# A change to a kernel

A Trainium2 kernel in raw Bass. Each change is traced through the code before it is run; then its result is given, and at the end why.

## The inputs

From the reference program:

~~~python
D_MODEL = 1024
BATCH = 1
SEQ = 256
DEPTH = 2
CTX_LEN = 256
GRID_W = 64
EPS = 1e-6
MLA_HEADS = 4
MLA_Q_RANK = 256
MLA_KV_RANK = 128
MLA_NOPE = 64
MLA_ROPE = 32
MLA_V = 64
ROPE_BASE = 10000.0
Q_BLOCK = 128
NA_HEADS = 4
NA_DIM = 64
NA_KR = 8
NA_KC = 16
ML_HEADS = 4
ML_QK = 64
ML_V = 128
ML_CHUNK = 128
N_EXPERTS = 16
D_EXPERT = 1024
EC_FACTOR = 2
MLA_W = MLA_HEADS * MLA_V
NA_W = NA_HEADS * NA_DIM
ML_W = ML_HEADS * ML_V
IN_SIZES = (MLA_Q_RANK, MLA_KV_RANK, MLA_ROPE,
            NA_W, NA_W, NA_W,
            ML_HEADS * ML_QK, ML_HEADS * ML_QK, ML_W, ML_W, 4 * ML_HEADS,
            3 * D_MODEL)
D_IN = sum(IN_SIZES)
kernel_name = 'hybrid_mla_natten_mlstm_ecmoe_diffusion'
_drawn_inputs = setup_inputs
def setup_inputs(seed: int = 0) -> dict:
    key = jax.random.key(seed)
    ks = iter(jax.random.split(key, 32))
    nrm = lambda shape, scale: jax.random.normal(next(ks), shape, jnp.float32) * scale
    L, D = DEPTH, D_MODEL
    f_bias = jnp.linspace(3.0, 6.0, ML_HEADS)
    gate_base = jnp.concatenate([jnp.zeros(ML_HEADS), f_bias, jnp.zeros(ML_HEADS), f_bias])
    return {
        'x': nrm((BATCH, SEQ, D), 1.0),
        'c': nrm((BATCH, D), 1.0),
        'ctx': nrm((BATCH, CTX_LEN, D), 1.0),
        'c_ctx': nrm((D,), 1.0),
        'w_mod': nrm((L, D, 6 * D), 0.5 * D ** -0.5),
        'b_mod': nrm((L, 6 * D), 0.02),
        'g_pre1': 1.0 + nrm((L, D), 0.02),
        'g_post1': 1.0 + nrm((L, D), 0.02),
        'g_pre2': 1.0 + nrm((L, D), 0.02),
        'g_post2': 1.0 + nrm((L, D), 0.02),
        'w_in': nrm((L, D, D_IN), D ** -0.5),
        'g_q': 1.0 + nrm((L, MLA_Q_RANK), 0.02),
        'g_kv': 1.0 + nrm((L, MLA_KV_RANK), 0.02),
        'w_uq': nrm((L, MLA_Q_RANK, MLA_HEADS, MLA_NOPE + MLA_ROPE), MLA_Q_RANK ** -0.5),
        'w_ukv': nrm((L, MLA_KV_RANK, MLA_HEADS, MLA_NOPE + MLA_V), MLA_KV_RANK ** -0.5),
        'rpb': nrm((L, NA_HEADS, 2 * NA_KR - 1, 2 * NA_KC - 1), 0.1),
        'b_ml_gates': gate_base + nrm((L, 4 * ML_HEADS), 0.1),
        'g_ml': 1.0 + nrm((L, ML_W), 0.02),
        'w_br_mla': nrm((L, MLA_W, D), MLA_W ** -0.5),
        'w_br_na': nrm((L, NA_W, D), NA_W ** -0.5),
        'w_br_ml': nrm((L, ML_W, D), ML_W ** -0.5),
        'w_out': nrm((L, D, D), D ** -0.5),
        'w_router': nrm((L, D, N_EXPERTS), D ** -0.5),
        'w_e1': nrm((L, N_EXPERTS, D, D_EXPERT), D ** -0.5),
        'w_e3': nrm((L, N_EXPERTS, D, D_EXPERT), D ** -0.5),
        'w_e2': nrm((L, N_EXPERTS, D_EXPERT, D), D_EXPERT ** -0.5),
    }
def setup_inputs(seed=0):
    import zlib
    import numpy as np
    out = dict(_drawn_inputs(seed))
    spreads = {}
    factors = {'g_post2': 3.091, 'g_q': 7.716, 'g_kv': 2.715, 'rpb': 5.281}
    for name, (base, spread) in spreads.items():
        noise = np.random.default_rng([zlib.crc32(name.encode()), seed]).standard_normal(out[name].shape)
        drawn = base * np.exp(spread * noise) if base else spread * noise
        out[name] = jnp.asarray(drawn.astype(out[name].dtype))
    for name, factor in factors.items():
        out[name] = (out[name] * factor).astype(out[name].dtype)
    return out
~~~

## The kernel

This version passes the check below. Parts that the changes do not touch are left out, as marked.

~~~python
from contextlib import ExitStack
import numpy as np
import concourse.bass as bass
from concourse import mybir
F32 = mybir.dt.float32
ALU = mybir.AluOpType
ACT = mybir.ActivationFunctionType
AX = mybir.AxisListType
P = 128
D = 1024
KD = D // P
CTX = 256
SEQ = 256
T = CTX + SEQ
EPS = 1e-6
NEG = -1e30
GRID_W = 64
HEADS = 4
# ... lines 19 to 21 left out
QK = NOPE + ROPE
NA_KR, NA_KC = 8, 16
RPB_R, RPB_C = 2 * NA_KR - 1, 2 * NA_KC - 1
# ... lines 25 to 29 left out
SLOT = 2048
BLK = SLOT // KD
C_CQ, C_CKV, C_NQ, C_NK, C_NV = 0, 256, 416, 672, 928
C_MQ, C_MK, C_MV, C_MO, C_MG, C_BG = 1184, 1440, 1696, 2208, 2720, 2736
MOD_GROUPS = [(l, g) for l in range(2) for g in range(3)]
# ... lines 35 to 49 left out
        self.tq = slice(self.t0, T)
# ... lines 51 to 73 left out
def before(name, l):
    return LAYER0[name] * l
SUMMED = [{2: 6, 3: 15}, {5: 6}]
# ... lines 77 to 88 stand in the diff
    loads += [("in", layer, c, BLK) for c in (C_CQ, C_MO, C_MO + BLK)]
    loads += [("in", layer, C_BG + m * D, BLK) for m in range(3)]
    loads += [("branch", layer, jp) for jp in range(2)]
    for jp in range(KD // 2):
        for m in range(3):
            if jp:
                loads += [("in", layer, C_BG + m * D + jp * BLK, BLK)]
            step = 3 * jp + m
            for u in (2 * step - 1, 2 * step):
                loads += [("mod", *MOD_GROUPS[o], k) for o, k in mods_summed(layer, u)]
        if 1 <= jp < KD // 2 - 1:
            loads += [("branch", layer, jp + 1)]
    loads += [("out", layer, nb) for nb in range(D // BLK)]
    return loads
def ring_loads(layer):
    return [w for w in weight_loads(layer) if w[0] != "branch"]
PROJECTIONS = ["gate_parts", "mq0", "gate_rows", "mq1", "mk0", "mk1", *(f"mv{h}{t}" for h in range(2) for t in range(4)),
# ... lines 106 to 116 stand in the diff
        else:
            b = turn % 4
            turn += 1
        same = [i for i, c in enumerate(PROJECTION_BANK) if c == b]
        BANK_USED_BY.append(same[-1] if same else None)
# ... lines 122 to 129 stand in the diff
for _e in range(N_EXP + 1):
    if _e < N_EXP:
        EXPERT_LOADS += [(_e, m, q) for m in range(2) for q in range(4)]
# ... lines 133 to 168 left out
    order = [(w, None) for w in weight_loads(l)]
# ... lines 170 to 172 left out
    ring = [e for e in experts if e[1] not in SPARE[l]]
# ... lines 174 to 181 left out
def backbone(nc, x, c, ctx, c_ctx, w_mod, b_mod, g_pre1, g_post1, g_pre2, g_post2, w_in, g_q, g_kv, w_uq, w_ukv,
             rpb, b_ml_gates, g_ml, w_br_mla, w_br_na, w_br_ml, w_out, w_router, w_e1, w_e3, w_e2, rope, out):
    with ExitStack() as stack:
# ... lines 185 to 187 left out
        def sem(name):
            if name not in sems:
                sems[name] = stack.enter_context(nc.semaphore(name))
            return sems[name]
        layers = [Layer(0), Layer(1)]
        X = sb("X", 4, D)
        ring = sb("ring", SLOTS, SLOT)
        held = sb("held", SLOT)
        rows = sb("rows", 7, 512)
        mod_tmp, b_row, g_row = (rows[:, i, :] for i in (4, 5, 6))
# ... lines 198 to 214 left out
        cT = sb("cT", KD, 32)
        modT = sb("modT", 2, 3, 4, 4, 2)
        bml = sb("bml", 2)
        one_add = sb("one_add", 3)
# ... lines 219 to 224 left out
        def view(at, *dims):
            n = int(np.prod(dims))
            assert at + n <= ARENA, (at, dims)
            v = arena[:, at:at + n]
            if len(dims) == 1:
                return v
            names = "abcde"[:len(dims)]
            return v.rearrange(f"p ({' '.join(names)}) -> p {' '.join(names)}",
                               **{k: d for k, d in zip(names, dims)})
# ... lines 234 to 239 stand in the diff
        aT = {"mla": view(6144, 2, T), "na": view(7168, 2, T)}
        mq = view(8192, 2, T)
        mk = view(9216, 2, T)
# ... lines 243 to 263 left out
        nq = view(18448, 2, T)
        nk = view(19472, 2, T)
        nv = view(20496, 4, HEADS * 64)
# ... lines 267 to 312 left out
        ps = stack.enter_context(nc.psum_tensor("ps", [P, 8, 512], F32))
        COL_C, COL_GQ, COL_GKV, COL_GML = 0, 16, 20, 22
        def mod_col(l, vec, k, s):
            return modT[:, l, vec // 2, k % 4, 2 * (vec % 2) + k // 4, s:s + 1]
        SH1, SC1, GT1, SH2, SC2, GT2 = range(6)
# ... lines 318 to 322 left out
        def w_slot(n):
            s = SLOT_OF[n]
            return spare_slots[s] if isinstance(s, str) else ring[:, s, :]
# ... lines 326 to 328 left out
        used = sem("weights_used")
# ... lines 330 to 332 left out
        def _(sp):
            for s, src in ((1, x), (0, ctx)):
                sp.dma_start(X[:, 2 * s:2 * s + 2, :], src.rearrange("a (c p) d -> p (a c) d", p=P)).then_inc(sem("x_loaded"), 16)
            sp.dma_start(vrow[0:8, :], c.rearrange("a (k p) -> (a k) p", p=P)).then_inc(small, 16)
            sp.dma_start(vrow[8:16, :], c_ctx.rearrange("(k p) -> k p", p=P)).then_inc(small, 16)
            sp.dma_start(vrow[16:20, :], g_q.rearrange("l (k p) -> (l k) p", p=P)).then_inc(small, 16)
            sp.dma_start(vrow[20:22, :], g_kv).then_inc(small, 16)
            sp.dma_start(vrow[22:30, :], g_ml.rearrange("l (k p) -> (l k) p", p=P)).then_inc(small, 16)
            sp.dma_start(rope_t[64:96, :, :], rope).then_inc(small, 16)
            def spare_free(l, name):
                if name[:3] == "mix" and name[3:].isdigit():
                    sp.wait_ge(sem("mg_branch"), before("mg_branch", l) + 24)
                    if l == 0:
                        sp.wait_ge(sem("mod_part"), 3 * KD + 4 + int(name[3:]) + 1)
                elif name == "held":
                    if l:
                        sp.wait_ge(used, expert_load(0, *EXPERT_LOADS[26]) + 1)
                    else:
                        sp.wait_ge(sem("mg_branch"), 24)
                elif name == "ctx_rows":
                    sp.wait_ge(sem("h1_tr"), 2 * 2)
                elif name == "mixer_consts":
                    sp.wait_ge(sem("roped"), before("roped", l) + 1)
                    sp.wait_ge(sem("proj_ready"), pj_index(l, "v3") + 1)
                elif name == "old_rows":
                    sp.wait_ge(sem("mod_tr"), 6)
                elif name == "ya0":
                    if l:
                        sp.wait_ge(sem("merged"), before("merged", l) + KD)
                    else:
                        sp.wait_ge(sem("x_post1"), 2)
                elif name in ("ya1", "gains"):
                    sp.wait_ge(sem("x_post1"), before("x_post1", l) + layers[l].nt)
                elif name == "yg":
                    sp.wait_ge(sem("n2_rstd"), before("n2_rstd", l) + layers[l].nt)
                    sp.wait_ge(sem("mod_summed"), 4)
                elif name == "xst1":
                    sp.wait_ge(sem("logit_parts"), before("logit_parts", l) + 2)
                else:
                    sp.wait_ge(sem("wo_ready"), before("wo_ready", l) + 4 * layers[l].nt)
            def load(n, dst, src):
                if isinstance(SLOT_OF[n], str):
                    spare_free(0 if n < BASE[1] else 1, SLOT_OF[n])
                elif PREVIOUS[n] is not None:
                    sp.wait_ge(used, PREVIOUS[n] + 1)
                sp.dma_start(dst, src).then_inc(landed(n), 16)
            for l in range(2):
                n_ring, n_expert = BASE[l], BASE[l] + len(ring_loads(l))
                for (kind, lw, *a), j in issue_order(l):
                    if kind == "mod4":
                        sp.wait_ge(sem("mg_branch"), 24)
                        if a[0] >= 4:
                            sp.wait_ge(sem("mod_part"), 3 * KD + a[0] - 3)
# ... lines 386 to 390 left out
                    if kind == "branch":
                        jp = a[0]
                        if jp < 2:
                            sp.wait_ge(sem("attn_score"), before("attn_score", l) + len(layers[l].units) // 2 + 1)
                        else:
                            sp.wait_ge(sem("mg_branch"), before("mg_branch", l) + 6 * (jp - 1))
                        cols = slice(jp * BLK, (jp + 1) * BLK)
# ... lines 398 to 402 left out
                    if kind == "max":
                        L, half = layers[l], a[0]
                        if half == 0:
                            sp.wait_ge(sem("rows_ready"), before("rows_ready", l) + 1)
                            for d in range(2):
                                dst = maxima[l].rearrange("(h d) t -> d h t", d=2)[d][:, L.tq]
                                sp.dma_start(dst, R3[32 * d:32 * d + HEADS, 2, L.tq]).then_inc(sem("maxima_stored"), 16)
                            sp.wait_ge(sem("maxima_stored"), 32 * (l + 1))
# ... lines 411 to 416 stand in the diff
                        load(n, w_slot(n)[:, 0:KD * a[1]].rearrange("p (k n) -> p k n", k=KD),
                             w_in[lw, :, a[0]:a[0] + a[1]].rearrange("(k p) n -> p k n", p=P))
                    elif kind == "out":
                        load(n, w_slot(n).rearrange("p (k n) -> p k n", k=KD),
                             w_out[lw, :, a[0] * BLK:(a[0] + 1) * BLK].rearrange("(k p) n -> p k n", p=P))
                    else:
                        e, m, q = a
                        load(n, w_slot(n), (w_e1, w_e3, w_e2)[m][l, e].rearrange("(q p k) n -> q p (k n)", q=4, p=P)[q])
                    if j is None:
                        n_ring += 1
            for s in range(2):
                sp.wait_ge(sem("x_post2"), before("x_post2", 1) + s + 1)
                sp.dma_start(out[0, s * P:(s + 1) * P, :], X[:, 2 + s, :]).then_inc(sem("out_stored"), 16)
            sp.wait_ge(sem("out_stored"), 32)
        @block.gpsimd
        def _(pool):
            done = [0]
            def own(ins):
                done[0] += 1
                ins.then_inc(sem("pool_own"), 1)
                pool.wait_ge(sem("pool_own"), done[0])
# ... lines 438 to 449 left out
            def mod_rows_load(o):
                l, g = MOD_GROUPS[o]
                if o:
                    pool.wait_ge(sem("mod_row"), o)
# ... lines 454 to 468 left out
            def mod_rows_wait():
                pool.wait_ge(sem("mod_rows_loaded"), rows_loaded[0])
                pool.nop().then_inc(sem("mod_rows_ready"), 1)
# ... lines 472 to 537 left out
            def rel_bias(l):
                pool.wait_ge(sem("sc_ready"), before("sc_ready", l) + HEADS)
                for r in range(2):
                    for h in range(HEADS):
                        at = ((l * HEADS + h) * RPB_R + NA_KR - 1 - 2 - r) * RPB_C + NA_KC - GRID_W
                        src = bass.AP(rpb.tensor, at, [[1, GRID_W], [RPB_C, 6], [1, GRID_W]])
# ... lines 544 to 572 left out
            def token_sums():
                pool.wait_ge(sem("n1_lat"), KD)
                pool.wait_ge(sem("n1_ctx"), KD)
                own(pool.tensor_tensor(S1, A21, A22, ALU.add))
                own(subtract(S2, S1, A11))
                pool.wait_ge(sem("proj_ready"), pj_index(0, "q3") + 1)
                own(subtract(S3, A11, A21))
                pool.wait_ge(sem("proj_ready"), pj_index(0, "gate5") + 1)
                own(subtract(S4, A12, S2))
                pool.nop().then_inc(sem("token_sums"), 1)
            def weight_sums(n):
                load = gate_block(n)
                B11, B12, B21, B22 = quarters(w_slot(load))
                pool.wait_ge(landed(load), 16 * USE[load])
                if n:
                    pool.wait_ge(sem("products"), 7 * (n - 1) + 1 + PRODUCTS.index("P5"))
                subtract(T1, B12, B11).then_inc(sem("weight_sums"), 1)
                pool.wait_ge(sem("weight_sums"), 4 * n + 1)
                if n:
                    pool.wait_ge(sem("products"), 7 * (n - 1) + 1 + PRODUCTS.index("P6"))
                subtract(T2, B22, T1).then_inc(sem("weight_sums"), 1)
                pool.wait_ge(sem("weight_sums"), 4 * n + 2)
                if n:
                    pool.wait_ge(sem("products"), 7 * (n - 1) + 1 + PRODUCTS.index("P4"))
# ... lines 597 to 605 left out
            def router_weights(l):
                pool.wait_ge(sem("mg_branch"), before("mg_branch", l) + 24)
                pool.wait_ge(sem("router_loaded"), 64 * (l + 1))
                pool.wait_ge(sem("mod_col"), 6 if l else 3)
                pool.wait_ge(sem("proj_ready"), pj_index(l, "q3") + 1)
# ... lines 611 to 618 left out
            for l, L in enumerate(layers):
# ... lines 620 to 627 left out
                for g in range(GROUPS):
# ... lines 629 to 638 left out
                    if g == 0:
                        pool.wait_ge(used, expert_load(l, 3, 0, 3) + 1 if l else expert_load(l, 2, 0, 3) + 1)
# ... lines 641 to 647 left out
        def _(pe):
            taken = [0]
            def next_slot():
                n = taken[0]
                taken[0] += 1
                pe.wait_ge(landed(n), 16 * USE[n])
                return w_slot(n)
            def transpose(o, i, n):
                return pe.transpose(o, i, ident[0:n, 0:n])
# ... lines 657 to 667 stand in the diff
                if mods:
                    o, k = mods[-1]
                    pe.wait_ge(sem("mod_part"), KD * (o - 1) + k + 1)
                taken[0] += len(mods)
                return len(mods)
            def mod_sum(o, acc):
                pe.wait_ge(sem("mod_part"), KD * o)
                pe.wait_ge(sem("mod_row"), o)
                streams = mod_streams(o)
                for s in streams:
                    for j in range(4):
                        mm = pe.matmul(ps[32 * j:32 * j + 32, 6, :], pick[:, s, :], acc[s][:, 512 * j:512 * j + 512],
                                       start=s == streams[0], stop=s == 1, skip_group_check=True)
                mm.then_inc(sem("mod_summed"), 1)
            def merge_mods(l, u):
                if l == 0 and u == 7:
                    mod_turn(1)
                for o, first in SUMMED[l].items():
                    if u == first + KD:
# ... lines 687 to 692 stand in the diff
                pe.wait_ge(sem("mod_row"), o + 1)
                if o:
                    pe.wait_ge(sem("mod_col"), o)
                for b in range(4):
                    cols = slice(128 * b, 128 * b + 128) if g == 0 else paired(b)
                    mm = transpose(ps[:, 7, 128 * b:128 * b + 128], src[:, cols], P)
                mm.then_inc(sem("mod_tr"), 1)
# ... lines 700 to 708 left out
            pj = [0]
# ... lines 710 to 716 left out
            def project(l, name, o, pairs, release=False):
# ... lines 718 to 722 left out
                for k, (a, b) in enumerate(pairs):
                    mm = pe.matmul(o(ps[:, PROJECTION_BANK[i], :]), a, b, start=k == 0, stop=k == len(pairs) - 1)
                    if k == 0 and slot_done[0]:
                        mm.then_inc(used, slot_done[0])
                        slot_done[0] = 0
                mm.then_inc(sem("proj_ready"), 1)
                slot_done[0] += release
            def blk(w, n=BLK):
                return w[:, 0:KD * n].rearrange("p (k n) -> p k n", k=KD)
            def feature_major(l, name, w, j, tok, release):
                project(l, name, lambda b: b[:, tok],
                        [(w[:, k, j * P:(j + 1) * P], hT[:, k, tok]) for k in range(KD)], release)
            def token_major(l, name, w, t, release):
                project(l, name, lambda b: b[:, 0:BLK],
                        [(hT[:, k, t * P:(t + 1) * P], w[:, k, :]) for k in range(KD)], release)
            for l, L in enumerate(layers):
                tq = L.tq
                if l == 0:
                    pe.wait_ge(sem("ident_ready"), 1)
# ... lines 742 to 753 stand in the diff
                        for k in range(KD):
                            mm = pe.matmul(ps[:, post_bank(t) + k // 4, k % 4 * P:(k % 4 + 1) * P], X[:, t, k * P:(k + 1) * P],
                                           diag[:, t, :], start=True, stop=True)
                            if k % 4 == 3:
                                mm.then_inc(sem("h1_tr"), 1)
# ... lines 759 to 773 stand in the diff
                    pj[0] += 1
                    if BANK_USED_BY[i] is not None:
                        pe.wait_ge(sem("proj_taken"), BANK_USED_BY[i] + 1)
                    for k in range(KD):
                        b = k % 4
# ... lines 779 to 799 stand in the diff
                for r in range(2):
                    for t in range(4):
                        mm = transpose(ps[:, 4, 256 * r + 64 * t:256 * r + 64 * t + 64],
                                       R3[0:64, r, t * P:(t + 1) * P], 64)
                mm.then_inc(sem("rows_tr"), 1)
                for half in range(2):
                    w = blk(next_slot())
# ... lines 807 to 812 left out
                pe.wait_ge(sem("proj_taken"), pj[0])
# ... lines 814 to 892 left out
                    .then_inc(sem("proj_ready"), 1)
# ... lines 894 to 926 left out
                def score(i):
                    kind, h, t = L.units[i]
# ... lines 929 to 937 left out
                def turn(i):
                    kind, h, t = L.units[i]
# ... lines 940 to 946 left out
                def values(i):
                    kind, h, t = L.units[i]
# ... lines 949 to 972 left out
                            mm.then_inc(sem("proj_ready"), 1)
# ... lines 974 to 981 left out
                            pe.wait_ge(sem("mod_row"), 2)
# ... lines 983 to 999 left out
                def branch_product(u, wb):
                    jp, m, half = u // 6, u // 2 % 3, u % 2
                    cols = slice(half * P, (half + 1) * P)
                    k0, src = ((0, aT["mla"]), (2, aT["na"]), (4, mT))[m]
# ... lines 1004 to 1103 left out
                        pe.wait_ge(sem("mod_col"), 6 if l else 4)
# ... lines 1105 to 1155 left out
                    pe.wait_ge(sem("mod_row"), 4)
                    for j in range(4):
                        mm = pe.matmul(ps[32 * j:32 * j + 32, 6, :], pick[:, 1, :], mod4_acc[j], start=True, stop=True)
                    mm.then_inc(sem("mod_summed"), 1)
# ... lines 1160 to 1180 left out
                            pe.wait_ge(sem("mod_row"), 5)
# ... lines 1182 to 1280 left out
                            pe.wait_ge(sem("mod_col"), 5)
# ... lines 1282 to 1306 left out
        def _(act):
            done = [0]
            def own(ins):
                done[0] += 1
                ins.then_inc(sem("act_own"), 1)
                act.wait_ge(sem("act_own"), done[0])
            def copy(o, i):
                return act.activation(o, i, ACT.Copy)
# ... lines 1315 to 1319 left out
            def mod_cols(o):
                l, g = MOD_GROUPS[o]
                act.wait_ge(sem("mod_tr"), o + 1)
                src = ps[:, 7, :].rearrange("p (b j r) -> p b j r", b=4, r=32)[:, :, :, 0:2]
                copy(modT[:, l, g, :, :, :], src).then_inc(sem("mod_col"), 1)
# ... lines 1325 to 1327 left out
            def h1_bank(t, b):
                act.wait_ge(sem("h1_tr"), 2 * t + b + 1)
                s_ = t // 2
                for i in range(4):
                    k = 4 * b + i
                    ins = act.activation(hT[:, k, t * P:(t + 1) * P], ps[:, post_bank(t) + b, i * P:(i + 1) * P], ACT.Identity,
                                         bias=mod_col(1, SH1, k, s_), scale=mod_col(1, SC1, k, s_))
                ins.then_inc(sem("h1_act"), 1)
            pj = [0]
            def bank(l, name):
                i = pj_index(l, name)
                assert i == pj[0]
                pj[0] += 1
                act.wait_ge(sem("proj_ready"), i + 1)
                return ps[:, PROJECTION_BANK[i], :]
            def took(ins):
                ins.then_inc(sem("proj_taken"), 1)
            def took_plain(o, i, func=ACT.Copy, scale=1.0):
                took(act.activation(o, i, func, scale=scale))
# ... lines 1347 to 1355 left out
            for l, L in enumerate(layers):
                tq, nt = L.tq, L.nt
                if l == 0:
                    act.wait_ge(sem("x_loaded"), 32)
                    for t in range(4):
                        norm_stat(1, t, junk1)
# ... lines 1362 to 1379 stand in the diff
                    took_plain(mq[:, 0, tq], bank(l, "mq0")[:, tq])
                act.wait_ge(sem("bml_loaded"), 128)
                b = bank(l, "gate_rows")
                for p0, row in ((0, rI), (64, rF)):
                    act.activation(row[p0:p0 + 32, :], b[p0:p0 + 32, :], ACT.Identity, bias=bml[p0:p0 + 32, l:l + 1])
                    ins = act.activation(row[p0 + 32:p0 + 64, :].rearrange("p (s t) -> p s t", s=2)[:, :, ::-1],
                                         b[p0 + 32:p0 + 64, :].rearrange("p (s t) -> p s t", s=2), ACT.Identity,
                                         bias=bml[p0 + 32:p0 + 64, l:l + 1])
                took(ins)
# ... lines 1389 to 1397 stand in the diff
                    .then_inc(sem("cols_ready"), 1)
                for half in range(2):
                    for t in range(4):
                        took_plain(mv1[:, t, 2 * half:2 * half + 2, 0:ML_V],
                                   bank(l, f"mv{half}{t}")[:, 0:256].rearrange("p (h v) -> p h v", h=2))
# ... lines 1403 to 1436 left out
                for j, (name, n_) in ((1, ("ckv_sum", P)), (0, ("cq_sum", Q_RANK))):
                    b = bank(l, name)
                    cols = tq if j == 0 else slice(0, T)
# ... lines 1440 to 1443 left out
                scale = float(np.float32(QK) ** np.float32(-0.5))
# ... lines 1445 to 1459 left out
                def pt_copy(i):
# ... lines 1461 to 1464 left out
                    copy(PT[i % 2][:, 0:n_], ps[:, 2 + i % 2, 0:n_]).then_inc(sem("attn_pt"), 1)
# ... lines 1466 to 1491 left out
                for u in range(24):
                    if l:
# ... lines 1494 to 1497 left out
                        src = early[u] if u < 6 else ps[:, u % 3, :]
                        dst = sg_m[u % 3]
                    elif u < 6:
                        if u >= 4:
                            act.wait_ge(sem("mg_used"), u - 2)
                        src, dst = early[u], sg_w[u % 4]
                    else:
# ... lines 1505 to 1508 left out
                        src = dst = sg_w[u % 4]
# ... lines 1510 to 1544 left out
                def parts_taken(js, n):
                    cols = slice(L.chunks[js[0]] * P, (L.chunks[js[-1]] + 1) * P)
# ... lines 1547 to 1587 left out
                for e in range(N_EXP + 1):
                    if e < N_EXP:
                        act.wait_ge(used, expert_load(l, e, 0, 3) + 1)
# ... lines 1591 to 1593 left out
                    if e:
                        act.wait_ge(sem("hid_tr"), before("hid_tr", l) + e)
                        copy(hidTs[l][:, 0:NW], ps[:, 2, 0:NW]).then_inc(sem("hidT_ready"), 1)
                    if e == N_EXP:
                        act.wait_ge(used, expert_load(l, N_EXP - 1, 2, 3) + 1)
# ... lines 1599 to 1640 left out
        def _(dve):
            done = [0]
            def own(ins):
# ... lines 1644 to 1656 stand in the diff
                                         op0=ALU.add, op1=ALU.mult).then_inc(sem("mod_row"), 1)
            def mod_part(o, k):
                lw = 1 if o == 5 else 0
                n = BASE[lw] + ring_loads(lw).index(("mod", *MOD_GROUPS[o], k))
# ... lines 1661 to 1665 left out
                if k == 0 and o > 1:
                    dve.wait_ge(sem("mod_summed"), o - 1)
# ... lines 1668 to 1674 left out
            def mod4_part(k):
# ... lines 1676 to 1679 left out
                for j in range(4):
                    cols = slice(512 * j, 512 * j + 512)
# ... lines 1682 to 1702 left out
            for l, L in enumerate(layers):
                tq, nt = L.tq, L.nt
                if l == 0:
                    for t in range(4):
                        norm_rows(t)
# ... lines 1708 to 1720 stand in the diff
                dve.wait_ge(sem("proj_taken"), pj_index(l, "gate_rows") + 1)
                fg = slice(64, 128)
                dve.scalar_tensor_tensor(out=rA[fg, :], in0=rF[fg, :], scalar=-1.0, in1=rF[fg, :],
# ... lines 1724 to 1748 left out
                def exponents(u):
# ... lines 1750 to 1755 left out
                    for s in range(4):
# ... lines 1757 to 1759 left out
                        dve.scalar_tensor_tensor(out=E[u % 2][:, s, t0 * P:t1 * P], in0=nm[:, t0 * P - L.t0:t1 * P - L.t0],
                                                 scalar=gcol[:, s, r:r + 1], in1=mask[:, m:m + (t1 - t0) * P],
                                                 op0=ALU.add, op1=ALU.min).then_inc(sem("e1_ready"), 1)
# ... lines 1763 to 1851 left out
                def row_max(i):
                    kind, h, t = L.units[i]
# ... lines 1854 to 1868 left out
                def head(i):
                    kind, h, t = L.units[i]
# ... lines 1871 to 1957 left out
                def post1(j, t):
# ... lines 1959 to 1961 left out
                    for nb in range(4):
                        o = 4 * j + nb
                        cols = slice(nb * BLK, (nb + 1) * BLK)
# ... lines 1965 to 2016 left out
                    dve.wait_ge(sem("mod_summed"), 4)
# ... lines 2018 to 2054 left out
                def scatter_add(g):
                    for o in range(NB_):
# ... lines 2057 to 2059 left out
                        dve.tensor_tensor(y, y, ps[:, 4 + o % 4, :], ALU.add).then_inc(sem("ya_added"), 1)
                gathered_lat(0)
                for e in range(N_EXP + 1):
# ... lines 2063 to 2069 left out
                    if e < N_EXP:
                        dve.wait_ge(sem("silu"), before("silu", l) + e + 1)
                        dve.wait_ge(used, expert_load(l, e, 1, 3) + 1)
                        dve.tensor_tensor(hids[l][:, 0:NW], sghs[l][:, 0:NW], ps[:, 1, 0:NW], ALU.mult)\
                            .then_inc(sem("hid_ready"), 1)
                    if e:
                        ee = (e - 1) % GROUP
                        dve.wait_ge(used, expert_load(l, e - 1, 2, 3) + 1)
# ... lines 2078 to 2089 left out
                def residual(j):
                    t = L.chunks[j]
                    dve.wait_ge(sem("post2_rstd"), before("post2_rstd", l) + j + 1)
                    dve.scalar_tensor_tensor(out=X[:, t, :], in0=Ya[:, t, :], scalar=stat[:, 40 + t:41 + t], in1=X[:, t, :],
                                             op0=ALU.mult, op1=ALU.add).then_inc(sem("x_post2"), 1)
# ... lines 2095 to 2097 left out
                if l == 0:
# ... lines 2099 to 2105 left out
                    h1_bank(0, 0)
                    h1_bank(0, 1)
                    h1_bank(1, 0)
# ... lines 2109 to 2116 stand in the diff
    return (4, 6, 0, 2)[t]
def turned_bank(L, j):
    return ((2, 6) if L.nt == 2 else (4, 6, 0, 4))[j]
# ... lines 2120 to 2122 left out
    si, c2, half = o // 4, (o // 2) % 2, o % 2
# ... lines 2124 to 2127 left out
    order = [(b, si) for b in range(2) for si in range(L.ns)] if g == 0 else [(b, si) for si in reversed(range(L.ns)) for b in range(2)]
# ... lines 2129 to 2154 left out
def kernel(**inputs):
# ... lines 2156 to 2161 left out
    for name in _INS:
        a = _np.ascontiguousarray(inputs[name])
        arrays[f"in_{name}_dram"] = a
        args.append(nc.dram_tensor(f"in_{name}_dram", a.shape, _mybir.dt.from_np(a.dtype), kind="ExternalInput").ap())
    a = rope_table()
    arrays["rope_dram"] = a
    args.append(nc.dram_tensor("rope_dram", a.shape, _mybir.dt.from_np(a.dtype), kind="ExternalInput").ap())
    args.append(nc.dram_tensor("out_0_dram", (1, SEQ, D), _mybir.dt.from_np(_np.dtype("float32")), kind="ExternalOutput").ap())
# ... lines 2170 to 2172 left out
~~~

## The check

Each version is built for the chip and then run in the instruction-level simulator with its race detector on. The run must end, and the outputs must be finite and agree with the reference within bounds. A version can fail by a data race, a semaphore race, a deadlock, NaN or inf, wrong values, a read of memory that it has not written, or a refusal by the build. The simulator fills memory that was never written with NaN and refuses most reads of bytes that still belong to an earlier tile.

## Change 1, to the kernel above

~~~diff
--- before.py
+++ after.py
@@ -77,12 +77,16 @@
 FIRST_SUMMED = [(0, 1), (2,), (3,), (4, 5), (6, 7), (), ()]
 def mods_summed(l, u):
     return [(o, u - first) for o, first in SUMMED[l].items() if first <= u < first + KD]
+HALVES = ((0, 1, 4, 5), (2, 3, 6, 7))
+FIRST_FEATURES = HALVES[0] + HALVES[1]
+FIRST_DONE = ("first_", "")
 def weight_loads(layer):
-    loads = [("mod", *MOD_GROUPS[0], k) for k in range(KD)] if layer == 0 else []
+    loads = [("modcols", q, j) for q in range(2) for j in range(4)] if layer == 0 else []
     for c, ks in zip((C_MQ, C_MK, C_MV, C_MV + BLK, C_NQ, C_NK, C_NV), FIRST_SUMMED):
         if c in (C_NQ, C_NV):
             loads.append(("max", layer, int(c == C_NV)))
-        loads.append(("in", layer, c, BLK))
+        if layer or c not in (C_MQ, C_MK):
+            loads.append(("in", layer, c, BLK))
         if layer == 0:
             loads += [("mod", *MOD_GROUPS[1], k) for k in ks]
     loads += [("in", layer, C_CKV, C_NQ - C_CKV)]
@@ -106,11 +110,14 @@
       "nq0", "nq1", "nk0", "nk1", *(f"nv{t}" for t in range(4)), "ckv", "kr_parts", "cq0", "cq1", "kr", "ckv_sum", "cq_sum",
       "mo0", "mo1", *(f"q{h}" for h in range(HEADS)), "k0", "k1", *(f"v{t}" for t in range(4)), "mo2", "mo3",
       *(f"gate{f}" for f in range(6))]
+FIRST_PROJECTIONS = ["mq0", "mq1", "mk0", "mk1", "gate_parts", "gate_rows"]
 PROJECTION_BANK, BANK_USED_BY = [], []
 def _assign_banks():
     turn = 0
-    for name in 2 * PROJECTIONS:
-        if name[:2] in ("nq", "nk", "nv"):
+    for i, name in enumerate(FIRST_PROJECTIONS + (2 * PROJECTIONS)[len(FIRST_PROJECTIONS):]):
+        if i < len(FIRST_PROJECTIONS):
+            b = (0, 1, 2, 3, 4, 7)[i]
+        elif name[:2] in ("nq", "nk", "nv"):
             b = 7
         elif name[:4] == "gate" and name[4] != "_":
             b = 6 + int(name[4]) % 2
@@ -122,8 +129,8 @@
         PROJECTION_BANK.append(b)
 _assign_banks()
 def pj_index(l, name):
-    if l == 0 and name in ("gate_parts", "mq0"):
-        return int(name == "gate_parts")
+    if l == 0 and name in FIRST_PROJECTIONS:
+        return FIRST_PROJECTIONS.index(name)
     return l * len(PROJECTIONS) + PROJECTIONS.index(name)
 GROUPS = N_EXP // GROUP
 EXPERT_LOADS = []
@@ -234,6 +241,7 @@
         hT = view(0, KD, T)
         mT = view(4096, HEADS, T)
         gate_sum = view(21008, 2, 2, 32)
+        first_mq = view(16400, SLOT)
         first_acc = [view(4096, SLOT), view(6144, SLOT)]
         kr_parts = view(15888, T)
         gate_parts = view(22032, T)
@@ -411,6 +419,15 @@
                         nt_ = T - L.t0
                         load(n, w_slot(n)[:, 0:4 * nt_].rearrange("p (u t) -> p u t", u=4),
                              maxima[l, 4 * half:4 * half + 4, L.tq].rearrange("(a u) t -> a u t", a=1).to_broadcast([P, 4, nt_]))
+                    elif kind == "modcols":
+                        q, strip = lw, a[0]
+                        if q == 1 and strip == 0:
+                            for w, col in ((first_mq, C_MQ), (held, C_MK)):
+                                sp.dma_start(w[:, :].rearrange("p (k n) -> p k n", k=KD),
+                                             w_in[0, :, col:col + BLK].rearrange("(k p) n -> p k n", p=P)).then_inc(sem(f"first_landed_{col}"), 16)
+                        at = MOD_GROUPS[0][1] * SLOT + 512 * strip + 256 * q
+                        load(n, w_slot(n).rearrange("p (k n) -> p k n", k=KD),
+                             w_mod[0, :, at:at + 256].rearrange("(k p) n -> p k n", p=P))
                     elif kind == "mod":
                         load(n, w_slot(n), w_mod[lw, a[1] * P:(a[1] + 1) * P, a[0] * SLOT:(a[0] + 1) * SLOT])
                     elif kind == "in":
@@ -657,11 +674,11 @@
             def keep_busy(n, cols):
                 for _ in range(n):
                     pe.matmul(ps[:, 1, 0:cols], ident[:, :], X[:, 3, 0:cols], start=True, stop=True)
-            def mod_product(o, k):
-                w = next_slot()
-                for j in range(4):
-                    mm = pe.matmul(ps[32 * j:32 * j + 32, 6, :], cT[:, k, :], w[:, 512 * j:512 * j + 512],
-                                   start=k == 0, stop=k == KD - 1, skip_group_check=True)
+            def first_mod(q, j):
+                w = next_slot().rearrange("p (k n) -> p k n", k=KD)
+                for k in range(KD):
+                    mm = pe.matmul(ps[32 * j:32 * j + 32, 5 + q, 0:256], cT[:, k, :], w[:, k, :], start=k == 0, stop=k == KD - 1,
+                                   skip_group_check=True)
                 mm.then_inc(used, 1)
             def mods_done(l, u):
                 mods = mods_summed(l, u - 2) + mods_summed(l, u - 1)
@@ -687,6 +704,14 @@
                         mod_sum(o, mod_acc)
                     if u == first + KD + 2:
                         mod_turn(o)
+            def first_mod_turn(q):
+                pe.wait_ge(sem(FIRST_DONE[q] + "mod_row"), 1)
+                if q:
+                    pe.wait_ge(sem("first_mod_col"), 1)
+                for i in range(2):
+                    b = 2 * q + i
+                    mm = transpose(ps[:, 7, 128 * i:128 * i + 128], mod_tmp[:, 128 * b:128 * b + 128], P)
+                mm.then_inc(sem(FIRST_DONE[q] + "mod_tr"), 1)
             def mod_turn(o):
                 l, g = MOD_GROUPS[o]
                 src = mod_tmp[:, :] if g == 0 else gate_row(l, g)
@@ -742,12 +767,10 @@
                     pe.wait_ge(sem("vrow_ready"), 1)
                     transpose(ps[:, 7, 0:30], vrow[0:30, :], 30).then_inc(sem("vrow_tr"), 1)
                     pe.wait_ge(sem("vcol_ready"), 1)
-                    for k in range(KD // 2):
-                        mod_product(0, k)
+                    for j in range(4):
+                        first_mod(0, j)
                     first_turn()
-                    for k in range(KD // 2, KD):
-                        mod_product(0, k)
-                    mod_turn(0)
+                    first_mod_turn(0)
                 else:
                     for t in range(4):
                         pe.wait_ge(sem("diag_ready"), t + 1)
@@ -759,15 +782,29 @@
                     pe.wait_ge(sem("h1_act"), 3)
                     pe.wait_ge(sem("h1_dve"), 5)
                 pe.wait_ge(sem("wgp_ready"), before("wgp_ready", l) + 1)
-                def first_rows_mq0(w):
-                    assert pj[0] == pj_index(0, "mq0")
-                    pj[0] += 1
-                    for k in range(KD):
-                        pe.wait_ge(sem("n1_lat"), k + 1)
-                        pe.wait_ge(sem("n1_ctx"), k + 1)
-                        mm = pe.matmul(ps[:, PROJECTION_BANK[pj_index(0, "mq0")], :], w[:, k, 0:P], hT[:, k, :],
-                                       start=k == 0, stop=k == KD - 1)
-                    mm.then_inc(sem("proj_ready"), 1)
+                def first_rows(k, names):
+                    for name in names:
+                        w, col = (first_mq, C_MQ) if name[:2] == "mq" else (held, C_MK)
+                        pe.wait_ge(sem(f"first_landed_{col}"), 16)
+                        j = int(name[2])
+                        mm = pe.matmul(ps[:, PROJECTION_BANK[pj_index(0, name)], :], w[:, :].rearrange("p (k n) -> p k n", k=KD)[:, k, j * P:(j + 1) * P],
+                                       hT[:, k, :], start=k == FIRST_FEATURES[0], stop=k == FIRST_FEATURES[-1], skip_group_check=True)
+                        if k == FIRST_FEATURES[-1]:
+                            assert pj[0] == pj_index(0, name)
+                            pj[0] += 1
+                            mm.then_inc(sem("proj_ready"), 1)
+                def first_projections():
+                    names = FIRST_PROJECTIONS[:4]
+                    for i, k in enumerate(FIRST_FEATURES):
+                        pe.wait_ge(sem("n1_lat"), i + 1)
+                        pe.wait_ge(sem("n1_ctx"), i + 1)
+                        first_rows(k, names[:2])
+                        if i == 3:
+                            first_mod_turn(1)
+                        first_rows(k, names[2:])
+                        if i in (0, 1, 2):
+                            for j in ((0,), (1, 2), (3,))[i]:
+                                first_mod(1, j)
                 def parts_of(name, stationary):
                     i = pj_index(l, name)
                     assert i == pj[0]
@@ -779,21 +816,22 @@
                         mm = pe.matmul(ps[32 * b:32 * b + 32, PROJECTION_BANK[i], :], stationary(k), hT[:, k, :],
                                        start=k < 4, stop=k >= 4, skip_group_check=True)
                     mm.then_inc(sem("proj_ready"), 1)
-                w = blk(next_slot())
                 if l == 0:
-                    first_rows_mq0(w)
+                    first_projections()
                     parts_of("gate_parts", lambda k: mgw[:, k, :])
                 else:
+                    w = blk(next_slot())
                     parts_of("gate_parts", lambda k: mgw[:, k, :])
                     feature_major(l, "mq0", w, 0, tq, False)
                 pe.wait_ge(sem("proj_taken"), pj_index(l, "gate_parts") + 1)
                 project(l, "gate_rows", lambda b: b[:, :], [(gate_sum.rearrange("p f d h -> p (f d h)"), gate_parts)])
-                feature_major(l, "mq1", w, 1, tq, True)
                 if l == 0:
                     first_mods(0)
-                w = blk(next_slot())
-                for j in range(2):
-                    feature_major(l, f"mk{j}", w, j, slice(0, T), j == 1)
+                else:
+                    feature_major(l, "mq1", w, 1, tq, True)
+                    w = blk(next_slot())
+                    for j in range(2):
+                        feature_major(l, f"mk{j}", w, j, slice(0, T), j == 1)
                 if l == 0:
                     first_mods(1)
                 pe.wait_ge(sem("rows_ready"), before("rows_ready", l) + 1)
@@ -1362,18 +1400,24 @@
                     for k in range(KD):
                         act.wait_ge(sem("n1_tr"), k + 1)
                         copy(hT[:, k, 0:CTX], ps[:, k % 2, 0:CTX]).then_inc(sem("raw_ctx"), 1)
-                    mod_cols(0)
-                    act.wait_ge(sem("mod_col"), 1)
                     act.wait_ge(sem("raw_ctx"), KD)
-                    for k in range(KD):
-                        v = hT[:, k, 0:CTX]
-                        act.activation(v, v, ACT.Identity, bias=mod_col(0, SH1, k, 0), scale=mod_col(0, SC1, k, 0))\
-                            .then_inc(sem("n1_ctx"), 1)
+                    for q in range(2):
+                        act.wait_ge(sem(FIRST_DONE[q] + "mod_tr"), 1)
+                        src = ps[:, 7, 0:256].rearrange("p (b j r) -> p b j r", b=2, r=32)[:, :, :, 0:2]
+                        copy(modT[:, 0, 0, 2 * q:2 * q + 2, :, :], src).then_inc(sem(FIRST_DONE[q] + "mod_col"), 1)
+                        act.wait_ge(sem(FIRST_DONE[q] + "mod_col"), 1)
+                        for k in HALVES[q]:
+                            v = hT[:, k, 0:CTX]
+                            act.activation(v, v, ACT.Identity, bias=mod_col(0, SH1, k, 0), scale=mod_col(0, SC1, k, 0))\
+                                .then_inc(sem("n1_ctx"), 1)
                 else:
                     for t in range(1, 4):
                         h1_bank(t, 1)
                 if l == 0:
-                    took_plain(mq[:, 0, tq], bank(l, "mq0")[:, tq])
+                    for c2 in range(2):
+                        took_plain(mq[:, c2, tq], bank(l, f"mq{c2}")[:, tq])
+                    for c2 in range(2):
+                        took_plain(mk[:, c2, :], bank(l, f"mk{c2}"), scale=0.125)
                     took_plain(gate_parts, bank(l, "gate_parts"))
                 else:
                     took_plain(gate_parts, bank(l, "gate_parts"))
@@ -1389,9 +1433,10 @@
                 act.wait_ge(sem("abs_f"), before("abs_f", l) + 1)
                 own(act.activation(rA[64:128, :], rA[64:128, :], ACT.Exp, scale=-1.0))
                 act.activation(rA[64:128, :], rA[64:128, :], ACT.Ln, bias=1.0).then_inc(sem("log1p"), 1)
-                took_plain(mq[:, 1, tq], bank(l, "mq1")[:, tq])
-                for c2 in range(2):
-                    took_plain(mk[:, c2, :], bank(l, f"mk{c2}"), scale=0.125)
+                if l:
+                    took_plain(mq[:, 1, tq], bank(l, "mq1")[:, tq])
+                    for c2 in range(2):
+                        took_plain(mk[:, c2, :], bank(l, f"mk{c2}"), scale=0.125)
                 act.wait_ge(sem("rows_tr"), before("rows_tr", l) + 1)
                 copy(gcol, ps[:, 4, 0:256].rearrange("p (t r) -> p t r", t=4))
                 act.activation(enm, ps[:, 4, 256:512].rearrange("p (t r) -> p t r", t=4), ACT.Exp, scale=-1.0)\
@@ -1644,13 +1689,17 @@
                 done[0] += 1
                 ins.then_inc(sem("dve_own"), 1)
                 dve.wait_ge(sem("dve_own"), done[0])
+            def first_mod_row(q):
+                cols = slice(256 * q, 256 * q + 256)
+                dve.wait_ge(used, 4 * q + 4)
+                dve.wait_ge(sem("mod_rows_ready"), 1)
+                own(dve.tensor_tensor(mod_tmp[:, cols], ps[:, 5 + q, 0:256], b_row[:, cols], ALU.add))
+                dve.scalar_tensor_tensor(out=mod_tmp[:, cols], in0=mod_tmp[:, cols], scalar=one_add[:, 0:1], in1=g_row[:, cols],
+                                         op0=ALU.add, op1=ALU.mult).then_inc(sem(FIRST_DONE[q] + "mod_row"), 1)
             def mod_row(o):
                 l, g = MOD_GROUPS[o]
                 dst = mod_tmp[:, :] if g == 0 else gate_row(l, g)
-                if o:
-                    dve.wait_ge(sem("mod_summed"), o)
-                else:
-                    dve.wait_ge(used, mod_loaded(o))
+                dve.wait_ge(sem("mod_summed"), o)
                 dve.wait_ge(sem("mod_rows_ready"), o + 1)
                 own(dve.tensor_tensor(dst, ps[:, 6, :], b_row[:, :], ALU.add))
                 dve.scalar_tensor_tensor(out=dst, in0=dst, scalar=one_add[:, g:g + 1], in1=g_row[:, :],
@@ -1708,13 +1757,14 @@
                     for k in range(KD):
                         dve.wait_ge(sem("n1_tr"), k + 1)
                         dve.tensor_copy(hT[:, k, CTX:T], ps[:, 2 + k % 2, 0:SEQ]).then_inc(sem("raw_lat"), 1)
-                    mod_row(0)
-                    dve.wait_ge(sem("mod_col"), 1)
                     dve.wait_ge(sem("raw_lat"), KD)
-                    for k in range(KD):
-                        v = hT[:, k, CTX:T]
-                        dve.tensor_scalar(v, v, mod_col(0, SC1, k, 1), mod_col(0, SH1, k, 1), ALU.mult, ALU.add)\
-                            .then_inc(sem("n1_lat"), 1)
+                    for q in range(2):
+                        first_mod_row(q)
+                        dve.wait_ge(sem(FIRST_DONE[q] + "mod_col"), 1)
+                        for k in HALVES[q]:
+                            v = hT[:, k, CTX:T]
+                            dve.tensor_scalar(v, v, mod_col(0, SC1, k, 1), mod_col(0, SH1, k, 1), ALU.mult, ALU.add)\
+                                .then_inc(sem("n1_lat"), 1)
                 if l == 0:
                     for k in FIRST_SUMMED[0]:
                         mod_part(1, k)
@@ -2109,8 +2159,6 @@
                     diagonal(3)
                     h1_bank(2, 0)
                     h1_bank(3, 0)
-def mod_loaded(o):
-    return ring_loads(0).index(("mod", *MOD_GROUPS[o], KD - 1)) + 1
 def mod_streams(o):
     return (1,) if o == 5 else (0, 1)
 def post_bank(t):
~~~

### Trace

1. Hunks in diff order.
- `weight_loads(0)`: eight `modcols` ring loads replace the eight group-0 `mod` loads; ring loads of C_MQ and C_MK go away in layer 0.
- `_assign_banks`, `pj_index`: the first six projections get banks 0, 1, 2, 3, 4, 7 and a new order.
- `first_mq` is arena 16400..18448.
- SP: `modcols` DMAs, plus DMAs into `first_mq` and `held` on `first_landed_1184` and `first_landed_1440`.
- PE: `first_mod` (banks 5, 6), `first_mod_turn` (bank 7), `first_projections` (banks 0..3).
- ACT: modulation columns and ctx rows in two halves; mq and mk evacuated first.
- DVE: `first_mod_row`, lat rows in halves; `mod_loaded` removed.

2. Modulation columns. For q=0, j=0, `at` is 0; q=1, j=2 gives 1024+256=1280; q=1, j=3 gives 1792, ending at 2048. Output is `ps[32j:32j+32, 5+q, 0:256]`. Formerly strip j covered columns 512j to 512j+512; the halves give the same data in `mod_tmp[:, 256q:256q+256]`. The weight view `(k p) n -> p k n` matches `cT[:, k, :]`. Eight loads fill 8×256=2048 elements each, exactly one slot.

3. Accumulation bits. Each `first_mod` runs k=0..7 with start at 0, stop at 7, in its own quadrant j. The Trainium skill's PSUM page says the start flag clears a bank for the quadrants written. Four values of j use four quadrants, so no group clears another. All 128 partitions have data before DVE reads the full bank.

4. Does DVE read early? `dve.wait_ge(used, 4 * q + 4)` asks for 4, then 8. The eight `first_mod` calls each increment `used` on the last matmul, and matmuls complete in order. Projections of mq and mk in layer 0 increment nothing on `used`. Values 4 and 8 therefore mean exactly halves 0 and 1. PE writes bank 6, not 5, while half 0 may be read; after used=8 it next writes banks 0..3 and 7. No conflict.

5. Layout in `modT`. `mod_col` uses b = k%4. Half 0 transposes blocks b=0,1, which serve k=0,1,4,5; half 1 has b=2,3, k=2,3,6,7. `HALVES` agrees. The source `ps[:, 7, 0:256]` splits as 2×4×32, destination `[2q:2q+2, :, :]` is 2×4×2 after the slice. For k=6, shift: b=2, j=1, strip 512+256=768=6×128. Correct.

6. Bank 7 reuse. The q=1 transposes wait for `first_mod_col` 1, which ACT's q=0 copy posts. Later `gate_rows` writes bank 7 after `proj_taken` 5; ACT had finished its q=1 copy and waited on `mod_col` first. Ordered. The earlier vrow transpose is followed by the wait on `vcol_ready`.

7. Is there a cycle? PE at i=0 needs n1_lat and n1_ctx 1, supplied by half 0 alone, then issues j=0; i=1 issues j=1,2; i=2 issues j=3, so used=8. At i=3 it waits for four of each, still half 0, then `mod_row` 1. DVE reaches `first_mod_row(1)` after its fourth lat row, posts `mod_row`; PE transposes, ACT posts `mod_col`, and both engines supply rows 5..8. No cycle in these lines. `pe.wait_ge(sem("wgp_ready"), ...)` now precedes half 1, whereas before the change it followed `mod_row` 1. Pool's `mod_rows_load(1)` waits for `mod_row` 1. Whether `wgp_ready` is posted behind that load lies in omitted lines, so nothing is found from it.

8. Accumulation in `first_projections`. Feature order is 0,1,4,5,2,3,6,7. Start is at k=0, stop at k=7, so the extremes agree. DVE and ACT produce rows in that same order, hence count i+1 proves row k. Banks 0..3 held raw transposes; DVE waits `raw_lat` 8 and ACT `raw_ctx` 8 before the first n1 increment, so those reads are finished. Increments at k=7 come in order mq0, mq1, mk0, mk1, matching indices 0..3 and PE's assertion.

9. ACT takes mq0, mq1, mk0, mk1, gate_parts, gate_rows: indices 0..5. The later mq1/mk copies are under `if l:`, and PE's layer-1 order stays gate_parts, mq0, gate_rows, mq1, mk0, mk1. DVE's gate_rows wait becomes 6, reached by these six takes.

10. Banks afterwards. `turn` starts at 0 at mv00, so mv00 takes bank 0 and waits for mq0's take. nq0 in bank 7 waits for gate_rows' take, 6. Bank 4 for `rows_tr`: gate_parts was taken before gate_rows, which precedes `rows_ready`. Layer 1 starts in a different bank (29 turns, so bank 1, formerly 35, bank 3), yet its h1 readers are all awaited (3+5=8) and `BANK_USED_BY` is recomputed. Hard-coded banks in omitted attention lines cannot be checked.

11. Ring progress. Loads 0..7 are modcols, 8, 9, 10 the first group-1 mods, 11 C_MV. `first_mods(0)` and `first_mods(1)` now follow each other without mk0 between; their release comes no later than a following projection. Load 11 needs only an entry among the eight modcols for any ring of four or more slots, so used=8 frees it.

12. New buffers. PE waits 16 on a separate semaphore for each DMA, the full count the skill's DMA page requires. `first_mq` starts where `kr_parts` ends (15888+512=16400) and ends at nq (18448). `first_acc` ends at 8192. In layer 0 the next load into `held` is behind `mg_branch`, which PE posts after mk1 in its own order. The other tenant of 16400..18448 is omitted.

13. `mod_tmp`: DVE writes columns 256..512 for half 1 and PE reads 0..256 for half 0, disjoint. `b_row` and `g_row` are reloaded only after `mod_row` 1, which half 1 posts. All `mod_row`, `mod_tr`, `mod_col` totals stay one per group. Operands are legal: DVE has one PSUM input, float32.

14. Weighing: no printed line yields a fault. The riskiest new access is the early DMA into `first_mq` and its read by PE, closed on the read side by `pe.wait_ge(sem(f"first_landed_{col}"), 16)`; the residual risks are the arena's other tenant and the producer of `wgp_ready`. A pass is forecast.

Verdict before the run: it passes the check (chance of passing: 77 in 100).

### Result

The version passed the check.

## Why change 1 passed

A near version failed with a data race:

~~~text
RaceCondition: Single-core race (core 0)
WRITE(ring) without proper synchronization with prior op WRITE(ring) that updates weights_landed_0 to 16, but this WRITE only waited on weights_landed_0 >= 0. Both are SDMA packets (numbered per (queue, engine) ring, over the whole run, in the order their producers registered them): prior is packets on HWDGE queue of SP (qSPDynamicHW) engines 0,1,2,3,4,5,6,7,8,9,10,11,12,13,14,15 (#8 on engine 0); current is packets on HWDGE queue of SP (qSPDynamicHW) engines 0,1,2,3,4,5,6,7,8,9,10,11,12,13,14,15 (#9 on engine 0): same ring (engine 0), but no packet from #8 up to (not including) #9 carries DMB [cut]
[cut]
~~~

From that version to this one:

~~~diff
--- before.py
+++ after.py
@@ -421,10 +421,10 @@
                              maxima[l, 4 * half:4 * half + 4, L.tq].rearrange("(a u) t -> a u t", a=1).to_broadcast([P, 4, nt_]))
                     elif kind == "modcols":
-                        q, j = lw, a[0]
-                        if q == 1 and j == 0:
+                        q, strip = lw, a[0]
+                        if q == 1 and strip == 0:
                             for w, col in ((first_mq, C_MQ), (held, C_MK)):
                                 sp.dma_start(w[:, :].rearrange("p (k n) -> p k n", k=KD),
                                              w_in[0, :, col:col + BLK].rearrange("(k p) n -> p k n", p=P)).then_inc(sem(f"first_landed_{col}"), 16)
-                        at = MOD_GROUPS[0][1] * SLOT + 512 * j + 256 * q
+                        at = MOD_GROUPS[0][1] * SLOT + 512 * strip + 256 * q
                         load(n, w_slot(n).rearrange("p (k n) -> p k n", k=KD),
                              w_mod[0, :, at:at + 256].rearrange("(k p) n -> p k n", p=P))
~~~

The SP loop is `for (kind, lw, *a), j in issue_order(l):`. It ends with `if j is None:` and `n_ring += 1`, and the printed entry `(w, None)` gives ring loads j = None. The new `modcols` branch could most easily break this count. It stays right because of `q, strip = lw, a[0]`, which leaves the loop's `j` untouched.

The near version wrote `q, j = lw, a[0]`. Then `j` was 0 to 3, the increment was skipped, and the next ring load reused the same n. The lines computing n are left out, so reuse of load 0 is likely rather than printed.

The message fits. Two SP writes to `ring` share `weights_landed_0`, and the later waited only for >= 0. `load` waits on `used` only if `PREVIOUS[n] is not None`, so a repeated load 0 has no wait. Eight DMAs precede the loads: two of X and six on `small`, rope's among them. At one packet per engine each, #8 and #9 are likely the first two `modcols` transfers.

The deciding rule is in the code: `n_ring` must advance once per ring load. That two DMAs on one queue are unordered is the DMA page's rule. With `strip`, the eight loads take n = 0 to 7, each with its own `PREVIOUS` entry.

On a chip. No chip run of this version is shown, and a pass in the simulator leaves that open.

The trace in hindsight. The forecast was right, but the deciding risk was never examined. Step 11 numbers the eight modcols 0..7 without testing `if j is None`, and step 14 names the `first_mq` DMA as riskiest; the near run broke in the ring count.

Step 3 is false: "before DVE reads the full bank". DVE reads `ps[:, 5 + q, 0:256]`, 256 of 512 columns.

Step 4 is false where it says "PE writes bank 6, not 5, while half 0 may be read". `first_mod_turn(0)` waits for `first_mod_row`, which DVE posts after its read of bank 5, and PE writes bank 6 only after that. The conclusion of no conflict stands.

Step 12's sentence on `held` agrees with the printed layer 0 case, which waits for `mg_branch` 24. The wait on `used` is the layer 1 case, which is not the next fill.

Step 11's "their release comes no later than a following projection" rests on left-out lines. The pass settles, for the simulator, the doubts about `wgp_ready` and the arena's other tenant.

To carry over. When a new branch is added inside a loop that emits loads, check every name it assigns against the loop variables read after the branch, here `j` before `n_ring += 1`, then count the load index over the first two trips.
